# A change to a kernel

A Trainium2 kernel in Tile. Each change is traced through the code before it is run; then its result is given, and at the end why.

## The inputs

From the reference program:

~~~python
D_MODEL = 1024
BATCH = 1
SEQ = 256
DEPTH = 2
D_MIX = D_MODEL
LRU_WIDTH = D_MIX // 2
LRU_BLOCKS = 8
LRU_BLOCK_W = LRU_WIDTH // LRU_BLOCKS
LRU_C = 8.0
CONV_WIDTH = 4
CONV_PAD = (CONV_WIDTH // 2, CONV_WIDTH - 1 - CONV_WIDTH // 2)
N_HEADS = 8
N_KV_HEADS = 2
KV_GROUP = N_HEADS // N_KV_HEADS
HEAD_DIM = (D_MIX - LRU_WIDTH) // N_HEADS
ATT_WIDTH = N_HEADS * HEAD_DIM
KV_WIDTH = N_KV_HEADS * HEAD_DIM
WINDOW = 128
BLOCK = 128
N_BUCKETS = 32
MAX_DISTANCE = 128
D_FF = ((8 * D_MODEL // 3 + 255) // 256) * 256
FFN_RES = 0.5
EPS = 1e-6
NEG_INF = -1e30
D_IN = 2 * LRU_WIDTH + ATT_WIDTH + 2 * KV_WIDTH
SPLITS = (LRU_WIDTH, 2 * LRU_WIDTH, 2 * LRU_WIDTH + ATT_WIDTH, 2 * LRU_WIDTH + ATT_WIDTH + KV_WIDTH)
kernel_name = 'hymba_style_rglru_swa_macaron_encoder'
~~~

The reference program's inputs, by name, type and shape:

~~~text
x: float32 [1, 256, 1024]
ffn1_norm: float32 [2, 1024]
ffn1_w_gate: float32 [2, 1024, 2816]
ffn1_w_up: float32 [2, 1024, 2816]
ffn1_w_down: float32 [2, 2816, 1024]
mix_norm: float32 [2, 1024]
w_in: float32 [2, 1024, 1792]
conv_w: float32 [2, 4, 512]
conv_b: float32 [2, 512]
lru_w_a: float32 [2, 2, 8, 64, 64]
lru_b_a: float32 [2, 2, 512]
lru_w_x: float32 [2, 2, 8, 64, 64]
lru_b_x: float32 [2, 2, 512]
lru_lambda: float32 [2, 2, 512]
attn_sink: float32 [2, 8]
rel_bias: float32 [32, 8]
lru_out_norm: float32 [2, 512]
attn_out_norm: float32 [2, 512]
w_out: float32 [2, 1024, 1024]
ffn2_norm: float32 [2, 1024]
ffn2_w_gate: float32 [2, 1024, 2816]
ffn2_w_up: float32 [2, 1024, 2816]
ffn2_w_down: float32 [2, 2816, 1024]
final_norm: float32 [1024]
~~~

## The kernel

This version passes the check below. Parts that the changes do not touch are left out, as marked.

~~~python
import math
from contextlib import ExitStack
import concourse.bass as bass
import concourse.tile as tile
from concourse import mybir
from concourse._compat import with_exitstack
F32 = mybir.dt.float32
F32R = mybir.dt.float32r
AF = mybir.ActivationFunctionType
ALU = mybir.AluOpType
PSUM = bass.MemoryType.PSUM
DRAM = bass.MemoryType.DRAM
DEPTH = 2
DM = 1024
KD = DM // 128
DFF = 2816
NM = DFF // 128
T = 256
LW = 512
NT = LW // 128
NH = 8
NKV = 2
EPS = 1e-6
# ... lines 24 to 29 stand in the diff
@with_exitstack
def encoder_kernel(
    ctx: ExitStack,
    tc: tile.TileContext,
    x: bass.AP,
    ffn1_norm: bass.AP,
    ffn1_w_gate: bass.AP,
    ffn1_w_up: bass.AP,
# ... lines 38 to 50 left out
    attn_out_norm: bass.AP,
# ... lines 52 to 60 left out
):
    nc = tc.nc
    pe, act, dve, pool = nc.tensor, nc.scalar, nc.vector, nc.gpsimd
    def P(name, bufs, **kw):
        return ctx.enter_context(tc.tile_pool(name=name, bufs=bufs, **kw))
    const = P("const", 1)
    raw_p = P("raw", RAWS)
    ring_p = P("ring", SLOTS)
    x_p = P("xhl", 1)
    res_p = P("res", 1)
    xn_p = P("xn", 1)
    gain_p = P("gain", 1)
    h_p = P("h", 8)
# ... lines 74 to 87 stand in the diff
    def add_raw(src, shape):
        raws.append((src, shape))
        return len(raws) - 1
    def add_half(name, pieces, form):
        index[name] = len(halves)
        halves.append((name, pieces, form))
    def cols(w, c):
        return add_raw(w[:, c:c + 256].rearrange("(k p) c -> p k c", p=128), "kc")
# ... lines 96 to 101 left out
    def plan_ffn(st, wg, wu, wd):
        def down(p):
            r = rows(wd, p * 256)
            for j in range(2):
                add_half((st, "d", 2 * p + j), [(r, j)], "rc")
        for p in range(NM // 2):
            rg = cols(wg, p * 256)
            ru = cols(wu, p * 256)
            if p == 0:
                for j in range(2):
                    head_half((st, "g", j), rg, j)
                    head_half((st, "u", j), ru, j)
            else:
                for j in range(2):
                    col_half((st, "g", 2 * p + j), rg, j)
                for j in range(2):
                    col_half((st, "u", 2 * p + j), ru, j)
                down(p - 1)
        down(NM // 2 - 1)
    def plan_mix(st, wi, wo):
        def two(name, c, i):
            r = cols(wi, c)
            for j in range(2):
                col_half((st, name, i + j), r, j)
        r = cols(wi, 1536)
        for j in range(2):
            head_half((st, "kv", j), r, j)
        two("xr", 0, 0)
        two("xr", 256, 2)
        two("gt", 512, 0)
        two("gt", 768, 2)
        ra = cols(wi, 1024)
        rb = cols(wi, 1280)
        for i in range(4):
            add_half((st, "q", i), [(ra, i * 64, 0, 64), (rb, i * 64, 64, 64)], "kc")
        for p in range(4):
            r = rows(wo, p * 256)
            for j in range(2):
                add_half((st, "o", 2 * p + j), [(r, j)], "rc")
# ... lines 141 to 145 left out
    for j, (_, pieces, _) in enumerate(halves):
        for pc in pieces:
            last_use[pc[0]] = j
    raw_t = {}
    slot_t = {}
    used = set()
    state = {"raw": 0, "half": 0, "freed": 0}
    def load_raw():
        r = state["raw"]
# ... lines 155 to 157 left out
        t = raw_p.tile([128, 2048], F32, tag="raw", name="raw")
        if shape == "kc":
            v = t.rearrange("p (k c) -> p k c", k=KD)
# ... lines 161 to 163 left out
        if r < 2:
            if r == 1:
                for j in range(2):
                    for q in range(2):
                        vv, ss = raw_t[q]
                        nc.sync.dma_start(out=vv[:, 4 * j:4 * j + 4, :], in_=ss[:, 4 * j:4 * j + 4, :])
# ... lines 170 to 173 left out
        state["raw"] = r + 1
    def prep_one():
        j = state["half"]
        name, pieces, form = halves[j]
        for pc in pieces:
            while state["raw"] <= pc[0]:
                load_raw()
        wh = ring_p.tile([128, 1024], F32R, tag="wh", name="wh")
        wl = ring_p.tile([128, 1024], F32R, tag="wl", name="wl")
        for pc in pieces:
            v = raw_t[pc[0]][0]
            if form == "kc":
                _, c, d, n = pc
                src = v[:, :, c:c + n]
                h3 = wh.rearrange("p (k c) -> p k c", k=KD)[:, :, d:d + n]
                l3 = wl.rearrange("p (k c) -> p k c", k=KD)[:, :, d:d + n]
            elif form == "kh":
                src = v[:, 4 * pc[1]:4 * pc[1] + 4, :]
                h3, l3 = (w.rearrange("p (k c) -> p k c", k=4) for w in (wh, wl))
            else:
                src = v[:, pc[1], :]
                h3, l3 = wh, wl
            act.activation(out=h3, in_=src, func=AF.Copy)
            dve.tensor_sub(out=l3, in0=src, in1=h3.bitcast(F32))
        slot_t[name] = (wh, wl)
        state["half"] = j + 1
        for pc in pieces:
# ... lines 201 to 213 stand in the diff
    eye_t = const.tile([128, 128], F32, name="eye_t")
    half_t = const.tile([128, 1], F32, name="half_t")
    ones_t = const.tile([128, 1], F32, name="ones_t")
    xt = [res_p.tile([128, DM], F32, name=f"x{t}", tag=f"x{t}") for t in range(2)]
    par = const.tile([128, NT, N_ROWS], F32, name="par")
    hba = const.tile([128, NT, 4], F32, name="hba")
    hbx = const.tile([128, NT, 4], F32, name="hbx")
    s_pos = const.tile([128, NT, 4], F32, name="s_pos")
    s_neg = const.tile([128, NT, 4], F32, name="s_neg")
    bias_t = const.tile([128, NH, 384], F32, name="bias_t")
    sink_t = const.tile([128, DEPTH, NH], F32, name="sink_t")
    gw = const.tile([128, 2, 2, NT, 128], F32, name="gw")
    xr_t = const.tile([128, NT, T + 4], F32, name="xr_t")
    gains = []
    for l in range(DEPTH):
        gains += [ffn1_norm[l], mix_norm[l], ffn2_norm[l]]
    gains.append(final_norm)
    gain_t = {}
# ... lines 232 to 238 stand in the diff
            for d in range(2):
                for e in range(2):
                    pool.dma_start(
                        out=gw[64 * e:64 * e + 64, a, d, :, 64 * e:64 * e + 64],
                        in_=w[l, d].rearrange("(t e) c o -> e c t o", e=2)[e],
                    )
    def two_k(name):
        return a_p.tile([128, 512], F32, tag="a", name=name)
    def load_x(t):
        for hf in range(2):
            sl = slice(hf * 512, hf * 512 + 512)
# ... lines 250 to 255 stand in the diff
        nc.scalar.dma_start(out=eye_t, in_=eye)
        gain_t[0] = g
    def setup_params():
        rows_t = two_k("rows_t")[:N_ROWS, :]
        srcs = [(R_CONVW, conv_w.rearrange("l j c -> (l j) c")), (R_CONVB, conv_b),
                (R_BA, lru_b_a.rearrange("l d c -> (l d) c")), (R_BX, lru_b_x.rearrange("l d c -> (l d) c")),
                (R_LAM, lru_lambda.rearrange("l d c -> (l d) c")), (R_GREC, lru_out_norm)]
        for r, s in srcs:
            pool.dma_start(out=rows_t[r:r + s.shape[0], :], in_=s)
        pool.dma_start(out=sink_t, in_=attn_sink.partition_broadcast(128))
        rb = mix_p.tile([33, NH], F32, tag="rb", name="rb")
        oh = two_k("oh")[:33, :]
# ... lines 268 to 285 stand in the diff
        ld = dram.tile([NH, 512], F32, name="ld")
        lb = dram.tile([NH, 128, 512], F32, name="lb")
        pool.dma_start(out=ld[:, :], in_=line)
        pool.dma_start(out=lb[:, :, :], in_=ld[:, :].rearrange("h (o c) -> h o c", o=1).to_broadcast([NH, 128, 512]))
        base = lb[:, :, :]
        pool.dma_start(out=bias_t, in_=bass.AP(base.tensor, base.offset + 127, [[511, 128], [128 * 512, NH], [1, 384]]))
        dve.tensor_scalar(hba, par[:, :, R_BA:R_BA + 4], 0.5, None, ALU.mult)
        dve.tensor_scalar(hbx, par[:, :, R_BX:R_BX + 4], 0.5, None, ALU.mult)
        lam = par[:, :, R_LAM:R_LAM + 4]
        t = {n: mix_p.tile([128, NT, 4], F32, tag="sp_" + n, name="sp_" + n) for n in ("p", "n", "w", "w2", "y")}
        dve.tensor_scalar(t["n"], lam, -1.0, 0.0, ALU.mult, ALU.max)
        dve.tensor_scalar(t["y"], lam, 0.0, None, ALU.max)
        dve.tensor_tensor(out=t["y"], in0=t["y"], in1=t["n"], op=ALU.add)
        act.activation(out=t["y"], in_=t["y"], func=AF.Exp, scale=-1.0 / 16)
        for _ in range(4):
            dve.tensor_tensor(out=t["y"], in0=t["y"], in1=t["y"], op=ALU.mult)
        dve.tensor_scalar(t["w"], t["y"], 2.0, None, ALU.add)
        dve.reciprocal(out=t["w"], in_=t["w"])
        dve.tensor_tensor(out=t["w"], in0=t["w"], in1=t["y"], op=ALU.mult)
        dve.tensor_tensor(out=t["w2"], in0=t["w"], in1=t["w"], op=ALU.mult)
        dve.tensor_scalar(t["p"], t["w2"], 1.0 / 17, None, ALU.mult)
        for k in range(7, 0, -1):
            dve.scalar_tensor_tensor(out=t["p"], in0=t["p"], scalar=1.0 / (2 * k + 1), in1=t["w2"], op0=ALU.add, op1=ALU.mult)
        dve.scalar_tensor_tensor(out=t["p"], in0=t["p"], scalar=1.0, in1=t["w"], op0=ALU.add, op1=ALU.mult)
        dve.scalar_tensor_tensor(out=t["p"], in0=t["p"], scalar=2.0, in1=t["n"], op0=ALU.mult, op1=ALU.add)
        dve.tensor_scalar(s_pos, t["p"], 4.0, None, ALU.mult)
        dve.tensor_scalar(s_neg, t["p"], -4.0, None, ALU.mult)
    xn_t = {}
    late_setup = []
    cur = {}
    def rstd_of(ss, n):
        st = st_p.tile([128, 2], F32, tag="rstd", name="rstd")
        if n == 2:
            dve.tensor_scalar(st[:, 0:1], ss[:, 0:1], ss[:, 1:2], EPS, ALU.add, ALU.add)
        else:
# ... lines 321 to 334 stand in the diff
            dve.scalar_tensor_tensor(out=xn[:, sl], in0=xt[t][:, sl], scalar=r, in1=gain_t[gi][:, sl],
# ... lines 336 to 342 stand in the diff
    def split_T(src, t, pname, dst):
        ps = bank(pname)
        for j in range(4):
            pe.transpose(ps[:, j * 128:(j + 1) * 128], src[:, j * 128:(j + 1) * 128], eye_t)
        for src, xh, xl in dst(ps):
            act.activation(out=xh, in_=src, func=AF.Copy)
            dve.tensor_sub(out=xl, in0=src, in1=xh.bitcast(F32))
    def transposes(t):
        if t == 0:
            new_x()
        xn = xn_t.pop(t)
        ts_ = slice(t * 128, (t + 1) * 128)
        parts = []
        for hf in range(2):
            ps = bank("ab"[t])
            for j in range(4):
                k = hf * 4 + j
                pe.transpose(ps[:, j * 128:(j + 1) * 128], xn[:, k * 128:(k + 1) * 128], eye_t)
                if j % 2:
                    p3 = ps[:, (j - 1) * 128:(j + 1) * 128].rearrange("p (k c) -> p k c", k=2)
                    parts.append((p3, cur["h"][:, k - 1:k + 1, ts_], cur["l"][:, k - 1:k + 1, ts_]))
        for p3, xh, xl in parts:
            act.activation(out=xh, in_=p3, func=AF.Copy)
        for p3, xh, xl in parts:
            dve.tensor_sub(out=xl, in0=p3, in1=xh.bitcast(F32))
    def natural(outs, ws, t):
        ts_ = slice(t * 128, (t + 1) * 128)
        xh, xl = cur["h"], cur["l"]
        for p in range(2):
            for k in range(KD):
                for dst, w in zip(outs, ws):
                    wh, wl = w[k // 4]
                    c = slice((k % 4) * 256, (k % 4) * 256 + 256)
                    if p == 0:
                        pe.matmul(dst, xh[:, k, ts_], wh[:, c], start=(k == 0), stop=False)
                        pe.matmul(dst, xh[:, k, ts_], wl[:, c], start=False, stop=False)
                    else:
                        pe.matmul(dst, xl[:, k, ts_], wh[:, c], start=False, stop=(k == KD - 1))
    def proj(dst, w, t0, t1):
        wh, wl = w
        xh, xl = cur["h"], cur["l"]
        for k in range(KD):
            ks = slice(k * 128, (k + 1) * 128)
            pe.matmul(dst, wh[:, ks], xh[:, k, t0:t1], start=(k == 0), stop=False)
            pe.matmul(dst, wh[:, ks], xl[:, k, t0:t1], start=False, stop=False)
            pe.matmul(dst, wl[:, ks], xh[:, k, t0:t1], start=False, stop=(k == KD - 1))
    def stream(acc, ah, al, w, t, hfs, first, last):
        wh, wl = w
        ts_ = slice(t * 128, (t + 1) * 128)
        for hf in hfs:
            cs = slice(hf * 512, hf * 512 + 512)
# ... lines 394 to 434 stand in the diff
                    pe.transpose(ps[:, c:c + 128], hn_t[t][:, m * 128:(m + 1) * 128], eye_t)
            for m in range(2):
                split_h(m, ps[:, m * T:(m + 1) * T])
        def gated(g, u):
            th = ep_p.tile([128, T], F32, tag="th", name="th")
            hf = ep_p.tile([128, T], F32, tag="hf", name="hf")
            act.activation(out=th, in_=g, func=AF.Tanh, scale=0.5)
            dve.scalar_tensor_tensor(out=hf, in0=th, scalar=1.0, in1=g, op0=ALU.add, op1=ALU.mult)
            dve.tensor_tensor(out=hf, in0=hf, in1=u, op=ALU.mult)
            return hf
        def split_h(m, src):
            hh = h_p.tile([128, T], F32R, tag="hh", name="hh")
            hl = h_p.tile([128, T], F32R, tag="hl", name="hl")
            act.activation(out=hh, in_=src, func=AF.Copy)
            dve.tensor_sub(out=hl, in0=src, in1=hh.bitcast(F32))
# ... lines 450 to 459 stand in the diff
            ps = gu_ps.pop(m)
            split_h(m, gated(ps[:, 0:T], ps[:, T:2 * T]))
        def dn(m, t, hfs, fin):
# ... lines 463 to 469 stand in the diff
        def tail(t, part):
            ms = range(NM - TAIL, NM)
# ... lines 472 to 491 stand in the diff
                gu(m, 0, T, True)
                epilogue(m)
                if m == HEAD:
                    head_end()
                if st == (0, 0):
                    if m == 4:
                        late_setup.append(setup_params())
                    if m == 9:
                        setup_params2(*late_setup.pop())
                while nd <= m - LAG and nd < NM - TAIL and m > HEAD:
# ... lines 502 to 508 stand in the diff
        ps_x = {}
        xc_t, ge_t, a_t, yh_t, yl_t = {}, {}, {}, {}, {}
        q_t = mix_p.tile([128, NT, T], F32, tag="q", name="q_t")
        k_t = mix_p.tile([128, T], F32, tag="k", name="k_t")
        kv_t = mix_p.tile([128, 2, 256], F32, tag="kv", name="kv_t")
        w_t = [w_p.tile([128, 4, T], F32, tag="w", name="w_t") for _ in range(2)]
        i_t = mix_p.tile([128, 2 * NT, T], F32, tag="i", name="i_t")
        late = {}
# ... lines 517 to 538 stand in the diff
        def xr_pair(i):
            two("xr", i, 0, T, True, ps_x)
            two("xr", i + 1, 0, T, True, ps_x)
            act.activation(out=xr_t[:, i:i + 2, 2:2 + T],
                           in_=ps_x[i // 2].rearrange("p (i c) -> p i c", i=2), func=AF.Copy)
            conv(i)
            conv(i + 1)
        def conv(c):
            w = lambda j: par[:, c, R_CONVW + 4 * l + j:R_CONVW + 4 * l + j + 1]
            b = par[:, c, R_CONVB + l:R_CONVB + l + 1]
            o = xc_t[c] = h_p.tile([128, T], F32R, tag="hh", name="xc").bitcast(F32)
# ... lines 550 to 580 stand in the diff
            act.activation(out=g, in_=ps, func=AF.Copy)
            act.activation(out=x2, in_=ps, func=AF.Square)
            dve.tensor_scalar(x2, x2, 0.044715, 1.0, ALU.mult, ALU.add)
            dve.tensor_tensor(out=x2, in0=x2, in1=g, op=ALU.mult)
            act.activation(out=x2, in_=x2, func=AF.Tanh, scale=math.sqrt(2.0 / math.pi))
            dve.scalar_tensor_tensor(out=g, in0=x2, scalar=1.0, in1=g, op0=ALU.add, op1=ALU.mult)
        def y_rec(c):
            g = ge_t[c]
            hs = i_t[:, 2 * c, :]
            dve.tensor_tensor(out=hs, in0=hs, in1=i_t[:, 2 * c + 1, :], op=ALU.add)
            dve.scalar_tensor_tensor(out=hs, in0=hs, scalar=0.5, in1=g, op0=ALU.mult, op1=ALU.mult)
            gr = par[:, c, R_GREC + l:R_GREC + l + 1]
            yh = yh_t[c] = h_p.tile([128, T], F32R, tag="hh", name="yh")
            yl_t[c] = h_p.tile([128, T], F32R, tag="hl", name="yl")
# ... lines 595 to 601 stand in the diff
            for b in range(2):
                for e in range(2):
                    es = slice(64 * e, 64 * e + 64)
                    pe.matmul(banks[e][:, b * T:(b + 1) * T], q_t[es, i, b * 128:(b + 1) * 128], k_t[es, :],
                              start=True, stop=True)
# ... lines 607 to 613 stand in the diff
                    dve.tensor_tensor_reduce(
                        pr[e][:, b, :], banks[e][:, b * T:(b + 1) * T], bias_t[:, h, 128 * (1 - b):128 * (1 - b) + T],
                        1.0, sink_t[:, l, h:h + 1], ALU.add, ALU.max, mx[:, 2 * e + b:2 * e + b + 1])
                dve.tensor_scalar(nm[:, 2 * e:2 * e + 2], mx[:, 2 * e:2 * e + 2], -1.0, None, ALU.mult)
                for b in range(2):
                    act.activation(out=pr[e][:, b, :], in_=pr[e][:, b, :], func=AF.Exp,
                                   bias=nm[:, 2 * e + b:2 * e + b + 1], accum_out=sm[:, e, b:b + 1])
            stat[i] = (pr, nm, sm)
        den_t = mix_p.tile([128, 2, NH], F32, tag="den", name="den_t")
        po = {}
        def att_pt(i):
            pr = stat[i][0]
            for e in range(2):
                ps = bank("b")
                for kb in range(2):
                    for b in range(2):
                        c = kb * T + b * 128
                        pe.transpose(ps[:, c:c + 128], pr[e][:, b, kb * 128:(kb + 1) * 128], eye_t)
                pt = late["pt"][:, e, :]
                act.activation(out=pt, in_=ps, func=AF.Copy)
        def att_pv(i):
            _, nm, sm = stat.pop(i)
            if not po:
                for b in range(2):
                    po[b] = bank("a")
            for e in range(2):
                h = i + 4 * e
                pt = late["pt"][:, e, :]
                for b in range(2):
                    for kb in range(2):
                        c = kb * T + b * 128
                        pe.matmul(po[b][:, h * 64:(h + 1) * 64], pt[:, c:c + 128], kv_t[:, kb, 128 + e * 64:128 + (e + 1) * 64],
                                  start=(kb == 0), stop=(kb == 1))
                se = st_p.tile([128, 2], F32, tag="se", name="se")
                act.activation(out=se, in_=nm[:, 2 * e:2 * e + 2], func=AF.Exp, bias=sink_t[:, l, h:h + 1])
                dve.tensor_tensor(out=den_t[:, :, h], in0=se, in1=sm[:, e, :], op=ALU.add)
# ... lines 650 to 656 stand in the diff
            ss = st_p.tile([128, 2], F32, tag="ss", name="ss")
            act.activation(out=late["pt"][:, t, :], in_=o, func=AF.Square, scale=1.0 / math.sqrt(LW), accum_out=ss[:, 0:1])
            r = rstd_of(ss, 1)
            dve.scalar_tensor_tensor(out=o, in0=o, scalar=r, in1=ga_t, op0=ALU.mult, op1=ALU.mult)
# ... lines 661 to 670 stand in the diff
            for hf in range(2):
                sl = slice(hf * 512, hf * 512 + 512)
                dve.scalar_tensor_tensor(out=xt[t][:, sl], in0=acc_r[t][hf], scalar=rr[t], in1=xt[t][:, sl],
                                         op0=ALU.mult, op1=ALU.add)
# ... lines 675 to 790 stand in the diff
            n = s + 1
            if n == 3 * DEPTH:
                boundary(tail, evac, n, None, last=True)
                break
            stages.append(mix(n // 3) if n % 3 == 1 else ffn((n // 3, n % 3), None))
            boundary(tail, evac, n, stages[n][0])
_INS = ['x', 'ffn1_norm', 'ffn1_w_gate', 'ffn1_w_up', 'ffn1_w_down', 'mix_norm', 'w_in', 'conv_w', 'conv_b',
        'lru_w_a', 'lru_b_a', 'lru_w_x', 'lru_b_x', 'lru_lambda', 'attn_sink', 'rel_bias', 'lru_out_norm',
        'attn_out_norm', 'w_out', 'ffn2_norm', 'ffn2_w_gate', 'ffn2_w_up', 'ffn2_w_down', 'final_norm']
_OUTS = [((1, 256, 1024), 'float32')]
def _constants():
# ... lines 802 to 806 left out
    large = 8 + (np.log(nf / np.float32(8)) / np.float32(math.log(16)) * np.float32(8)).astype(np.int32)
# ... lines 808 to 814 left out
def kernel(**inputs):
# ... lines 816 to 823 left out
    for name in _INS + list(consts):
        a = _np.ascontiguousarray(consts[name] if name in consts else inputs[name])
        arrays[f"in_{name}_dram"] = a
        args.append(nc.dram_tensor(f"in_{name}_dram", a.shape, _mybir.dt.from_np(a.dtype), kind="ExternalInput").ap())
    for i, (shape, dtype) in enumerate(_OUTS):
        dt = _mybir.dt.from_np(_np.dtype(dtype))
        args.append(nc.dram_tensor(f"out_{i}_dram", shape, dt, kind="ExternalOutput").ap())
# ... lines 831 to 834 left out
~~~

## The check

Each version is built for the chip and then run in the instruction-level simulator with its race detector on. The run must end, and the outputs must be finite and agree with the reference within bounds. A version can fail by a data race, a semaphore race, a deadlock, NaN or inf, wrong values, a read of memory that it has not written, or a refusal by the build. The simulator fills memory that was never written with NaN and refuses most reads of bytes that still belong to an earlier tile. Tile gives a tile its slot at its first write; tiles of one tag take their slots in the order in which the code first writes them, while other ready work may be reordered; a deadlock over slots is found when the kernel is built.

## Change 1, to the kernel above

~~~diff
--- before.py
+++ after.py
@@ -24,6 +24,8 @@
 SLOTS = 8
 RAWS = 3
 LAG = 2
+AHEAD = 5
+FRONT = 400
 TAIL = 4
 HEAD = 2
 R_CONVW, R_CONVB, R_BA, R_BX, R_LAM, R_GREC, N_ROWS = 0, 8, 10, 14, 18, 22, 24
@@ -74,14 +76,20 @@
     ep_p = P("ep", 2)
     st_p = P("st", 3)
     mix_p = P("mix", 1)
+    pr_p = P("pr", 2)
     a_p = P("a", 4)
     w_p = P("w", 2)
     ps_a = P("ps_a", 2, space=PSUM)
     ps_b = P("ps_b", 2, space=PSUM)
-    ps_g = P("ps_g", 4, space=PSUM)
+    ps_g = P("ps_g", 2, space=PSUM)
+    ps_c = P("ps_c", 2, space=PSUM)
     dram = P("dram", 1, space=DRAM)
     def bank(pool_):
-        return {"a": ps_a, "b": ps_b, "g": ps_g}[pool_].tile([128, 512], F32, tag=pool_, name="ps_" + pool_)
+        if pool_ == "gc":
+            turn.append(turn.pop(0))
+            pool_ = turn[0]
+        return {"a": ps_a, "b": ps_b, "g": ps_g, "c": ps_c}[pool_].tile([128, 512], F32, tag=pool_, name="ps_" + pool_)
+    turn = ["c", "g"]
     halves = []
     index = {}
     raws = []
@@ -201,13 +209,15 @@
             if last_use[pc[0]] == j:
                 del raw_t[pc[0]]
                 load_raw()
-    def pump(limit=99):
-        while limit > 0 and state["half"] < len(halves):
+    def prefetch(target):
+        while state["half"] <= min(target, len(halves) - 1):
             j = state["half"]
             if j >= SLOTS and halves[j - SLOTS][0] not in used:
                 return
             prep_one()
-            limit -= 1
+    def W(*name):
+        prefetch(index[name] + AHEAD)
+        return slot_t[name]
     def done(name):
         used.add(name)
         del slot_t[name]
@@ -232,7 +242,7 @@
     def load_gain(i):
         if i < len(gains):
             g = gain_p.tile([128, DM], F32, tag="g", name="g")
-            pool.dma_start(out=g, in_=gains[i].partition_broadcast(128))
+            nc.sync.dma_start(out=g, in_=gains[i].partition_broadcast(128))
             gain_t[i] = g
     def load_gates(l):
         for a, w in ((0, lru_w_a), (1, lru_w_x)):
@@ -250,6 +260,9 @@
             nc.sync.dma_start(out=xt[t][:, sl], in_=x[0, t * 128:(t + 1) * 128, sl])
     def setup_early():
         dve.memset(half_t, -0.5)
+        dve.memset(ones_t, 1.0)
+        dve.memset(gw, 0.0)
+        dve.memset(xr_t, 0.0)
         load_x(0)
         g = gain_p.tile([128, DM], F32, tag="g", name="g")
         nc.scalar.dma_start(out=g, in_=gains[0].partition_broadcast(128))
@@ -268,18 +281,14 @@
         pool.memset(rb[32:33, :], -1e30)
         pool.dma_start(out=rb[0:32, :], in_=rel_bias)
         pool.dma_start(out=oh, in_=onehot)
-        pool.memset(ones_t, 1.0)
-        pool.memset(gw, 0.0)
-        pool.memset(xr_t, 0.0)
         load_gates(0)
-        load_gain(1)
         return rows_t, rb, oh
     def setup_params2(rows_t, rb, oh):
-        ps = bank("g")
+        ps = bank("gc")
         for c in range(NT):
             pe.transpose(ps[:, c * N_ROWS:(c + 1) * N_ROWS], rows_t[:, c * 128:(c + 1) * 128], eye_t[:N_ROWS, :N_ROWS])
         act.activation(out=par.rearrange("p a b -> p (a b)"), in_=ps[:, :NT * N_ROWS], func=AF.Copy)
-        ps = bank("g")
+        ps = bank("gc")
         pe.matmul(ps[:NH, :], rb, oh, start=True, stop=True)
         line = two_k("line")[:NH, :]
         act.activation(out=line, in_=ps[:NH, :], func=AF.Copy)
@@ -321,14 +330,17 @@
             dve.tensor_scalar(st[:, 0:1], ss[:, 0:1], EPS, None, ALU.add)
         pool.tensor_tensor(out=st[:, 1:2], in0=st[:, 0:1], in1=half_t, op=ALU.pow)
         return st[:, 1:2]
+    ss_t = {}
+    def squares(t, hf):
+        if hf == 0:
+            ss_t[t] = st_p.tile([128, 2], F32, tag="ss", name="ss")
+            xn_t[t] = xn_p.tile([128, DM], F32, tag="xn", name="xn")
+        sl = slice(hf * 512, hf * 512 + 512)
+        act.activation(out=xn_t[t][:, sl], in_=xt[t][:, sl], func=AF.Square,
+                       scale=1.0 / math.sqrt(DM), accum_out=ss_t[t][:, hf:hf + 1])
     def norm(t, gi, dst=None):
-        ss = st_p.tile([128, 2], F32, tag="ss", name="ss")
-        xn = xn_p.tile([128, DM], F32, tag="xn", name="xn")
-        for hf in range(2):
-            sl = slice(hf * 512, hf * 512 + 512)
-            act.activation(out=xn[:, sl], in_=xt[t][:, sl], func=AF.Square,
-                           scale=1.0 / math.sqrt(DM), accum_out=ss[:, hf:hf + 1])
-        r = rstd_of(ss, 2)
+        r = rstd_of(ss_t[t], 2)
+        xn = xn_t[t]
         w = 512 if dst is not None else 256
         for c in range(0, DM, w):
             sl = slice(c, c + w)
@@ -336,7 +348,6 @@
                                      op0=ALU.mult, op1=ALU.mult)
             if dst is not None:
                 nc.sync.dma_start(out=dst[:, sl], in_=xn[:, sl])
-        xn_t[t] = xn
     def new_x():
         cur["h"] = x_p.tile([128, KD, T], F32R, tag="xh", name="xh")
         cur["l"] = x_p.tile([128, KD, T], F32R, tag="xl", name="xl")
@@ -394,41 +405,48 @@
             pe.matmul(acc[hf], ah[:, ts_], wh[:, cs], start=first, stop=False)
             pe.matmul(acc[hf], ah[:, ts_], wl[:, cs], start=False, stop=False)
             pe.matmul(acc[hf], al[:, ts_], wh[:, cs], start=False, stop=last)
+    def front():
+        return tc.high_priority(offset=FRONT)
     def boundary(tail, evac, gi, head, last=False):
-        load_gain(gi)
         tail(0, 0)
-        evac(0)
-        norm(0, gi, out[0, 0:128, :] if last else None)
+        with front():
+            for hf in range(2):
+                evac(0, hf)
+                squares(0, hf)
+            norm(0, gi, out[0, 0:128, :] if last else None)
+        tail(1, 1)
+        with front():
+            evac(1, 0)
+            if not last:
+                transposes(0)
+            squares(1, 0)
+        tail(1, 2)
+        with front():
+            evac(1, 1)
+            squares(1, 1)
+            norm(1, gi, out[0, 128:256, :] if last else None)
         if last:
-            tail(1, 0)
-            evac(1)
-            norm(1, gi, out[0, 128:256, :])
             return
-        tail(1, 1)
-        transposes(0)
-        pump(2)
-        tail(1, 2)
-        evac(1)
-        norm(1, gi)
         head(0)
-        transposes(1)
+        with front():
+            transposes(1)
         head(1)
-        pump()
+        load_gain(gi + 1)
     def ffn(st, acc_done):
         gu_ps = {}
         hh_t = {}
         acc = {}
         hn_t = {}
         def head(t):
-            ps = [bank("g")[:, 0:256] for _ in range(2)]
-            natural(ps, [[slot_t[st, n, j] for j in range(2)] for n in "gu"], t)
+            ps = [bank("gc")[:, 0:256] for _ in range(2)]
+            natural(ps, [[W(st, n, j) for j in range(2)] for n in "gu"], t)
             hn_t[t] = gated(*ps)
             if t == 1:
                 for n in "gu":
                     for j in range(2):
                         done((st, n, j))
         def head_end():
-            ps = bank("g")
+            ps = bank("gc")
             for t in range(2):
                 for m in range(2):
                     c = m * T + t * 128
@@ -450,10 +468,10 @@
             hh_t[m] = (hh, hl)
         def gu(m, t0, t1, fin):
             if m not in gu_ps:
-                gu_ps[m] = bank("g")
+                gu_ps[m] = bank("gc")
             ps = gu_ps[m]
             for nm, c in (("g", 0), ("u", T)):
-                proj(ps[:, c + t0:c + t1], slot_t[st, nm, m], t0, t1)
+                proj(ps[:, c + t0:c + t1], W(st, nm, m), t0, t1)
                 if fin:
                     done((st, nm, m))
         def epilogue(m):
@@ -463,7 +481,7 @@
             if t not in acc:
                 acc[t] = [bank("ab"[t]) for _ in range(2)]
             hh, hl = hh_t[m]
-            stream(acc[t], hh, hl, slot_t[st, "d", m], t, hfs, m == 0, m == NM - 1)
+            stream(acc[t], hh, hl, W(st, "d", m), t, hfs, m == 0, m == NM - 1)
             if fin:
                 done((st, "d", m))
                 del hh_t[m]
@@ -472,20 +490,13 @@
             if part in (0, 1):
                 for m in ms:
                     dn(m, t, (0,), False)
-            if part == 0:
+            if part in (0, 2):
                 for m in ms:
                     dn(m, t, (1,), t == 1)
-            elif part == 1:
-                for m in ms[:2]:
-                    dn(m, t, (1,), t == 1)
-            else:
-                for m in ms[2:]:
-                    dn(m, t, (1,), t == 1)
-        def evac(t):
-            for hf in range(2):
-                sl = slice(hf * 512, hf * 512 + 512)
-                dve.scalar_tensor_tensor(out=xt[t][:, sl], in0=acc[t][hf], scalar=0.25, in1=xt[t][:, sl],
-                                         op0=ALU.mult, op1=ALU.add)
+        def evac(t, hf):
+            sl = slice(hf * 512, hf * 512 + 512)
+            dve.scalar_tensor_tensor(out=xt[t][:, sl], in0=acc[t][hf], scalar=0.25, in1=xt[t][:, sl],
+                                     op0=ALU.mult, op1=ALU.add)
         def body():
             nd = 0
             for m in range(HEAD, NM):
@@ -502,7 +513,6 @@
                     dn(nd, 0, (0, 1), False)
                     dn(nd, 1, (0, 1), True)
                     nd += 1
-                pump()
         return head, body, tail, evac
     def mix(l):
         st = (l, 1)
@@ -517,22 +527,22 @@
         ga_t = mix_p.tile([128, LW], F32, tag="ga", name="ga_t")
         def two(name, i, t0, t1, fin, tmp):
             if i // 2 not in tmp:
-                tmp[i // 2] = bank("g")
+                tmp[i // 2] = bank("gc")
             c = (i % 2) * T
-            proj(tmp[i // 2][:, c + t0:c + t1], slot_t[st, name, i], t0, t1)
+            proj(tmp[i // 2][:, c + t0:c + t1], W(st, name, i), t0, t1)
             if fin:
                 done((st, name, i))
         def head(t):
             if t == 0:
-                ps_x["kv"] = bank("g")
+                ps_x["kv"] = bank("gc")
             ps = ps_x["kv"]
-            natural([ps[:, t * 256:t * 256 + 256]], [[slot_t[st, "kv", j] for j in range(2)]], t)
+            natural([ps[:, t * 256:t * 256 + 256]], [[W(st, "kv", j) for j in range(2)]], t)
             if t == 1:
                 for j in range(2):
                     done((st, "kv", j))
                 act.activation(out=kv_t.rearrange("p t c -> p (t c)"), in_=ps, func=AF.Copy)
         def head_end():
-            ps = bank("g")
+            ps = bank("gc")
             for t in range(2):
                 pe.transpose(ps[:, t * 128:(t + 1) * 128], kv_t[:, t, 0:128], eye_t)
             act.activation(out=k_t, in_=ps[:, 0:T], func=AF.Copy)
@@ -550,31 +560,35 @@
             dve.tensor_scalar(o, xr_t[:, c, 0:T], w(0), b, ALU.mult, ALU.add)
             for j in range(1, 4):
                 dve.scalar_tensor_tensor(out=o, in0=xr_t[:, c, j:j + T], scalar=w(j), in1=o, op0=ALU.mult, op1=ALU.add)
-        def lru_gate(c, d):
-            ps = bank("g")
-            for a in range(2):
-                pe.matmul(ps[:, a * T:(a + 1) * T], gw[:, a, d, c, :], xc_t[c], start=True, stop=True)
-            n = c * 2 + d
-            pc = 2 * l + d
-            if d == 0:
-                a_t[c] = two_k("a_t").rearrange("p (d c) -> p d c", d=2)
-            w, i, a = w_t[n // 4][:, n % 4, :], i_t[:, n, :], a_t[c][:, d, :]
-            act.activation(out=w, in_=ps[:, 0:T], func=AF.Tanh, scale=0.5, bias=hba[:, c, pc:pc + 1])
-            act.activation(out=i, in_=ps[:, T:2 * T], func=AF.Tanh, scale=0.5, bias=hbx[:, c, pc:pc + 1])
-            act.activation(out=a, in_=w, func=AF.Exp, scale=s_neg[:, c, pc:pc + 1], bias=s_neg[:, c, pc:pc + 1])
-            act.activation(out=w, in_=w, func=AF.Tanh, scale=s_pos[:, c, pc:pc + 1], bias=s_pos[:, c, pc:pc + 1])
-            a2 = ep_p.tile([128, T], F32, tag="hf", name="a2")
-            act.activation(out=a2, in_=a, func=AF.Square)
-            dve.scalar_tensor_tensor(out=w, in0=a2, scalar=1.0, in1=w, op0=ALU.add, op1=ALU.mult)
-            dve.scalar_tensor_tensor(out=i, in0=i, scalar=1.0, in1=xc_t[c], op0=ALU.add, op1=ALU.mult)
-        def lru_scan(c, d):
-            n = c * 2 + d
-            w, i, a = w_t[n // 4][:, n % 4, :], i_t[:, n, :], a_t[c][:, d, :]
-            dve.scalar_tensor_tensor(out=i, in0=i, scalar=0.5, in1=w, op0=ALU.mult, op1=ALU.mult)
-            if d == 0:
-                dve.tensor_tensor_scan(i, a, i, 0.0, ALU.mult, ALU.add)
-            else:
-                dve.tensor_tensor_scan(i[:, ::-1], a[:, ::-1], i[:, ::-1], 0.0, ALU.mult, ALU.add)
+        def lru_gate(c):
+            a_t[c] = a_p.tile([128, 2, T], F32, tag="a", name="a_t")
+            w2, i2 = w_t[c // 2][:, 2 * (c % 2):2 * (c % 2) + 2, :], i_t[:, 2 * c:2 * c + 2, :]
+            if "a2" not in late:
+                late["a2"] = xn_p.tile([128, DM], F32, tag="xn", name="a2").rearrange("p (e d c) -> p e d c", e=2, d=2)
+            a2 = late["a2"][:, c % 2]
+            pss = [bank("gc") for _ in range(2)]
+            for d in range(2):
+                for a in range(2):
+                    pe.matmul(pss[d][:, a * T:(a + 1) * T], gw[:, a, d, c, :], xc_t[c], start=True, stop=True)
+            for d in range(2):
+                pc = 2 * l + d
+                ps, w, i, a = pss[d], w2[:, d, :], i2[:, d, :], a_t[c][:, d, :]
+                act.activation(out=w, in_=ps[:, 0:T], func=AF.Tanh, scale=0.5, bias=hba[:, c, pc:pc + 1])
+                act.activation(out=i, in_=ps[:, T:2 * T], func=AF.Tanh, scale=0.5, bias=hbx[:, c, pc:pc + 1])
+                act.activation(out=a, in_=w, func=AF.Exp, scale=s_neg[:, c, pc:pc + 1], bias=s_neg[:, c, pc:pc + 1])
+                act.activation(out=w, in_=w, func=AF.Tanh, scale=s_pos[:, c, pc:pc + 1], bias=s_pos[:, c, pc:pc + 1])
+            act.activation(out=a2, in_=a_t[c], func=AF.Square)
+            dve.scalar_tensor_tensor(out=w2, in0=a2, scalar=1.0, in1=w2, op0=ALU.add, op1=ALU.mult)
+            dve.scalar_tensor_tensor(out=i2, in0=i2, scalar=1.0,
+                                     in1=xc_t[c].rearrange("p (o c) -> p o c", o=1).to_broadcast([128, 2, T]),
+                                     op0=ALU.add, op1=ALU.mult)
+        def lru_scan(c):
+            w2, i2 = w_t[c // 2][:, 2 * (c % 2):2 * (c % 2) + 2, :], i_t[:, 2 * c:2 * c + 2, :]
+            dve.scalar_tensor_tensor(out=i2, in0=i2, scalar=0.5, in1=w2, op0=ALU.mult, op1=ALU.mult)
+            a, i = a_t[c][:, 0, :], i2[:, 0, :]
+            dve.tensor_tensor_scan(i, a, i, 0.0, ALU.mult, ALU.add)
+            a, i = a_t[c][:, 1, :], i2[:, 1, :]
+            dve.tensor_tensor_scan(i[:, ::-1], a[:, ::-1], i[:, ::-1], 0.0, ALU.mult, ALU.add)
         def gelu(c, ps):
             x2 = ep_p.tile([128, T], F32, tag="th", name="x2")
             g = ge_t[c] = h_p.tile([128, T], F32R, tag="hl", name="ge").bitcast(F32)
@@ -595,7 +609,13 @@
             act.activation(out=yh, in_=hs, func=AF.Copy, scale=gr)
             dve.scalar_tensor_tensor(out=yl_t[c], in0=hs, scalar=gr, in1=yh.bitcast(F32),
                                      op0=ALU.mult, op1=ALU.subtract)
-            act.activation(out=late["sq"][:, c, :], in_=hs, func=AF.Square, scale=1.0 / math.sqrt(LW))
+            if c % 2:
+                sq = late["sq"]
+                hp = i_t.rearrange("p (c d) t -> p c d t", d=2)[:, c - 1:c + 1, 0, :]
+                act.activation(out=sq[:, c - 1:c + 1, :], in_=hp, func=AF.Square, scale=1.0 / math.sqrt(LW))
+            if c == 3:
+                dve.tensor_tensor(out=sq[:, 0:2, :], in0=sq[:, 0:2, :], in1=sq[:, 2:4, :], op=ALU.add)
+                dve.tensor_tensor(out=sq[:, 0, :], in0=sq[:, 0, :], in1=sq[:, 1, :], op=ALU.add)
         stat = {}
         def att_logits(i):
             banks = [bank("g") for _ in range(2)]
@@ -607,7 +627,7 @@
             mx = st_p.tile([128, 4], F32, tag="mx", name="mx")
             nm = st_p.tile([128, 4], F32, tag="nm", name="nm")
             sm = st_p.tile([128, 2, 2], F32, tag="sm", name="sm")
-            pr = [two_k("pr").rearrange("p (b c) -> p b c", b=2) for _ in range(2)]
+            pr = [pr_p.tile([128, 2, T], F32, tag=f"pr{e}", name="pr") for e in range(2)]
             for e in range(2):
                 h = i + 4 * e
                 for b in range(2):
@@ -650,7 +670,7 @@
         def att_norm(t):
             rc = st_p.tile([128, NH, 1], F32, tag="rc", name="rc")
             dve.reciprocal(out=rc[:, :, 0], in_=den_t[:, t, :])
-            o = two_k("o")
+            o = late["o"][:, t, :]
             dve.tensor_tensor(out=o.rearrange("p (h d) -> p h d", h=NH),
                               in0=po[t].rearrange("p (h d) -> p h d", h=NH),
                               in1=rc.to_broadcast([128, NH, 64]), op=ALU.mult)
@@ -661,10 +681,11 @@
             return o
         acc_r, acc_a = {}, {}
         rr = {}
-        def rec(t):
-            acc_r[t] = [bank("g") for _ in range(2)]
-            for k in range(4):
-                stream(acc_r[t], yh_t[k], yl_t[k], slot_t[st, "o", k], t, (0, 1), k == 0, k == 3)
+        def rec(t, ks):
+            if t not in acc_r:
+                acc_r[t] = [bank("cg"[t]) for _ in range(2)]
+            for k in ks:
+                stream(acc_r[t], yh_t[k], yl_t[k], W(st, "o", k), t, (0, 1), k == 0, k == 3)
                 if t == 1:
                     done((st, "o", k))
         def rec_evac(t):
@@ -675,116 +696,106 @@
         def rec_stats():
             for t in range(2):
                 ps = bank("b")
-                for c in range(NT):
-                    pe.matmul(ps[:, 0:1], late["sq"][:, c, t * 128:(t + 1) * 128], ones_t, start=(c == 0), stop=(c == NT - 1))
+                pe.matmul(ps[:, 0:1], late["sq"][:, 0, t * 128:(t + 1) * 128], ones_t, start=True, stop=True)
                 rr[t] = rstd_of(ps, 1)
         def att_mm(k, t, hfs, fin):
             if t not in acc_a:
                 acc_a[t] = [bank("ab"[t]) for _ in range(2)]
-            stream(acc_a[t], yh_t[4 + k], yl_t[4 + k], slot_t[st, "o", 4 + k], t, hfs, k == 0, k == 3)
+            stream(acc_a[t], yh_t[4 + k], yl_t[4 + k], W(st, "o", 4 + k), t, hfs, k == 0, k == 3)
             if fin:
                 done((st, "o", 4 + k))
         def tail(t, part):
             if part in (0, 1):
                 for k in range(4):
                     att_mm(k, t, (0,), False)
-            if part == 0:
+            if part in (0, 2):
                 for k in range(4):
                     att_mm(k, t, (1,), t == 1)
-            elif part == 1:
-                for k in range(2):
-                    att_mm(k, t, (1,), t == 1)
-            else:
-                for k in range(2, 4):
-                    att_mm(k, t, (1,), t == 1)
-        def evac(t):
-            for hf in range(2):
-                sl = slice(hf * 512, hf * 512 + 512)
-                dve.tensor_tensor(out=xt[t][:, sl], in0=acc_a[t][hf], in1=xt[t][:, sl], op=ALU.add)
+        def evac(t, hf):
+            sl = slice(hf * 512, hf * 512 + 512)
+            dve.tensor_tensor(out=xt[t][:, sl], in0=acc_a[t][hf], in1=xt[t][:, sl], op=ALU.add)
         def body():
-            pool.dma_start(out=ga_t, in_=attn_out_norm[l].partition_broadcast(128))
+            nc.sync.dma_start(out=ga_t, in_=attn_out_norm[l].partition_broadcast(128))
             g_ps, q_ps = {}, {}
             def gate(i):
                 two("gt", i, 0, T, True, g_ps)
                 if i % 2:
                     for j in (i - 1, i):
                         gelu(j, g_ps[i // 2][:, (j % 2) * T:(j % 2 + 1) * T])
-                pump()
             def q(i):
                 two("q", i, 0, T, True, q_ps)
                 if i % 2:
                     act.activation(out=q_t[:, i - 1:i + 1, :], in_=q_ps[i // 2].rearrange("p (i c) -> p i c", i=2),
                                    func=AF.Copy, scale=0.125)
-                pump()
-            def lru(c):
-                for d in range(2):
-                    lru_gate(c, d)
             xr_pair(0)
             head_end()
-            pump()
             xr_pair(2)
-            pump()
             gate(0)
+            lru_gate(0)
             gate(1)
-            lru(0)
+            lru_gate(1)
+            q(0)
             gate(2)
-            lru(1)
+            lru_gate(2)
+            q(1)
             gate(3)
-            lru(2)
-            q(0)
-            lru(3)
-            q(1)
+            lru_gate(3)
             for w in w_t:
                 act.activation(out=w, in_=w, func=AF.Sqrt)
             if l == 0:
                 load_gates(1)
-            for c in range(2):
-                for d in range(2):
-                    lru_scan(c, d)
+            q(2)
             att_logits(0)
-            q(2)
             q(3)
-            for c in range(2, 4):
-                for d in range(2):
-                    lru_scan(c, d)
-            att_logits(1)
-            late["sq"] = w_p.tile([128, 4, T], F32, tag="w", name="sq")
-            late["pt"] = w_p.tile([128, 4, T], F32, tag="w", name="pt").rearrange("p (e a) c -> p e (a c)", e=2)
+            for c in range(NT):
+                lru_scan(c)
+            t_h = x_p.tile([128, KD, T], F32R, tag="xh", name="t_h").bitcast(F32)
+            t_l = x_p.tile([128, KD, T], F32R, tag="xl", name="t_l").bitcast(F32)
+            late["sq"] = t_h[:, 0:4, :]
+            late["pt"] = t_h[:, 4:8, :].rearrange("p (e a) c -> p e (a c)", e=2)
+            late["o"] = t_l[:, 0:4, :].rearrange("p (e a) c -> p e (a c)", e=2)
             for i in range(4):
                 att_pt(i)
-                if i < 2:
-                    att_logits(i + 2)
+                if i < 3:
+                    att_logits(i + 1)
                 y_rec(i)
+                rec(0, [i])
                 att_pv(i)
             rec_stats()
-            rec(0)
+            rec_evac(0)
+            rec(1, range(2))
             o0 = att_norm(0)
-            rec_evac(0)
-            rec(1)
             o1 = att_norm(1)
-            rec_evac(1)
             for k in range(4, 8):
                 yh_t[k] = h_p.tile([128, T], F32R, tag="hh", name="yh")
                 yl_t[k] = h_p.tile([128, T], F32R, tag="hl", name="yl")
-            for t, o in ((0, o0), (1, o1)):
+            def o_split(t, o):
                 ts_ = slice(t * 128, (t + 1) * 128)
                 split_T(o, t, "b", lambda ps: [
                     (ps[:, j * 128:(j + 1) * 128], yh_t[4 + j][:, ts_], yl_t[4 + j][:, ts_]) for j in range(4)])
-            pump()
+            o_split(0, o0)
+            rec(1, range(2, 4))
+            o_split(1, o1)
+            rec_evac(1)
         return head, body, tail, evac
     with tc.manual_schedule(engines={mybir.EngineType.PE, mybir.EngineType.SP, mybir.EngineType.Pool}):
         setup_early()
         for _ in range(RAWS):
             load_raw()
         stages = [ffn((0, 0), None)]
-        norm(0, 0)
-        transposes(0)
-        norm(1, 0)
-        pump(4)
+        with front():
+            for hf in range(2):
+                squares(0, hf)
+            norm(0, 0)
+            transposes(0)
+            for hf in range(2):
+                squares(1, hf)
+            norm(1, 0)
         stages[0][0](0)
-        transposes(1)
+        with front():
+            transposes(1)
         stages[0][0](1)
-        pump()
+        load_gain(1)
         for s in range(3 * DEPTH):
             _, body, tail, evac = stages[s]
             body()
~~~

### Trace

1. The diff, hunk by hunk.
- Constants: `AHEAD`, `FRONT` appear.
- Pools: `pr_p` (2 buffers) is added, `ps_g` shrinks from 4 banks to 2, and `ps_c` with 2 banks is added. `bank("gc")` alternates tags through `turn`.
- `pump` becomes `prefetch`/`W`. It touches the ring tags `wh`, `wl` and the raw slots.
- Gain loads move to SP. The memsets of `ones_t`, `gw`, `xr_t` move to `setup_early` on VectorE.
- `setup_params2` takes two "gc" banks.
- `norm` splits into `squares` and `norm`, on tags `ss`, `xn`. `boundary` is reordered under `front()`.
- ffn: head, head_end and gu use "gc"; tail parts and per-half `evac` change.
- mix: `two`, head, head_end use "gc". `lru_gate` takes two banks per block and an `xn` tile for `a2`. `lru_scan` is batched.
- `y_rec` sums squares in `sq`; `pr` moves to `pr_p`; `o`, `pt`, `sq` move onto `xh`/`xl` tiles. `rec` uses `"cg"[t]`; the order in `body` changes.
- The start sequence changes.

2. PSUM total: a 2 + b 2 + g 2 + c 2 = 8 banks, which is exactly the 8 that the Trainium skill's PSUM page gives per partition. It fits.

3. Ring: does `prefetch` always supply what `W` reads? In mix, the halves are kv 0-1, xr 2-5, gt 6-9, q 10-13, o 14-21. `q(0)` asks for up to 15. Half 15 needs half 7 (gt1) used, and `gate(1)` ran before. `q(1)` asks for 16, which needs half 8 (gt2), used by `gate(2)`. The last, half 21, needs half 13 (q3), which is used before the attention loop ends. Eight slots hold o0..o7. `done` on o0 comes in `rec(1, range(2))`. No lookup is missing.

4. SP order: each raw load waits only for preps written earlier in the code, and those wait for matmuls of halves already in `used`. `load_gain(gi + 1)` follows `norm(1, gi)`, the last reader of the single gain buffer. No wait points forward here.

5. `xn`, one buffer: at a boundary `squares(0,0)` makes it, `transposes(0)` reads it, and `squares(1,0)` makes the next. `transposes(1)` reads that before the body, where `lru_gate(0)` takes the slot for `a2`: 1024 columns viewed as 2 x 2 x 256. Its last use is `lru_gate(3)`, ahead of the next `squares(0,0)`. The order is sound.

6. `t_h`, `t_l` reuse `xh`, `xl` once `q(3)`, the last `proj`, has read `cur`. `sq` is blocks 0-3, `pt` blocks 4-7, `o` blocks 0-3 of `t_l`. `y_rec(1)` writes sq 0-1, `y_rec(3)` writes sq 2-3, and the adds fold all four into block 0, which `rec_stats` multiplies by `ones_t`. `hp` picks rows 2(c-1) and 2c of `i_t`, both final by then. The sum over 512 channels is preserved, and every byte read has been written.

7. Memsets: `gw` is zeroed before `load_gates(0)` writes its diagonal blocks; `xr_t` is zeroed and `ones_t` is set to 1.0 before use. All are VectorE writes to SBUF.

8. The "gc" rotation. `turn = ["c", "g"]`; the first call pops "c" to the back and `pool_ = turn[0]` gives "g". So odd calls give g and even calls give c. Calls in ffn (0,0):
- head(0), head(1): two each, calls 1-4.
- gu for m = 2..21: 20 calls.
- head_end at m = 2: 1 call.
- setup_params2 at m = 9: 2 calls.
Total 27. Within it, each `gu_ps` bank is released by `epilogue(m)` before much else is taken, so four banks suffice.

9. mix(0) continues:
- kv head: 28 (c).
- xr_pair(0): 29. head_end: 30. xr_pair(2): 31.
- gate(0): 32 (c), held to gate(1). lru_gate(0): 33 g, 34 c. The c pool then holds two, which fits.
- lru_gate(1): 35, 36.
- q(0): 37 (g), held to q(1). gate(2): 38 (c), held to gate(3). lru_gate(2): 39 g, 40 c. Both pools hold two, which fits.
- lru_gate(3): 41, 42.
- q(2): 43, odd, so tag g. It is `q_ps[1]`.

10. Is `q_ps[1]` free before the next user of g? The printed order is `q(2)`, `att_logits(0)`, `q(3)`. In `q(i)` the reading activation runs only `if i % 2`, so the tile allocated at `q(2)` gets its last matmuls and its read at `q(3)`. It stays live through `att_logits(0)`, which does `banks = [bank("g") for _ in range(2)]`, with both from a pool of 2.

11. PE order by hand in `att_logits(0)`: b=0,e=0 first-writes `banks[0]` and takes the second g slot. b=0,e=1 first-writes `banks[1]` and needs a third. One slot is held by `q_ps[1]` until the activation after `q(3)`'s matmuls. The other is held by `banks[0]`, which still awaits the b=1 matmul and the `tensor_tensor_reduce` reads. Both releases depend on PE instructions written later.

12. Can PE run `q(3)` early? `tc.manual_schedule(engines={PE, SP, Pool})` names PE, so PE keeps the written order. `front()` does not surround this part. The c pool has free banks, but the tag is fixed at "g". The wait is circular.

13. Recheck of the parity, since all depends on it. Mix makes kv 1 + xr 2 + head_end 1 + gate 2 + lru_gate 8 + q 2 = 16 calls, with q(2) the sixteenth: 27 + 16 = 43. The neighbouring helpers `gated`, `conv`, `gelu`, `rstd_of` take no bank; `transposes` and `split_T` use a or b. For layer 1: 43 + 25 + 25 = 93, and 93 + 16 = 109, odd as well. The count stands, and both layers meet it. In the earlier code g had four banks and `att_logits(0)` came before `q(2)`, so the overlap did not exist.

14. Remaining places: `rec(0, [i])` holds both c banks while later logits use g, then `rec(1)` takes g after `att_logits(3)` is read. `po` holds a, with `att_pt` on b. Tag `hh` needs 4 xc + 4 yh = 8, and the four extra `yh` reuse xc slots. Nothing further blocks there.

15. Weighing: numerics and initialisation trace clean. The expected failure is the slot cycle on tag g in mix(0), at the first write of `banks[1]` in `att_logits(0)`. It holds on every schedule that keeps PE order, and should be reported while the kernel is built.

Verdict before the run: it deadlocks (chance of passing: 8 in 100).

### Result

The version deadlocked.

~~~text
DeadlockException: Deadlock detected!
Tile ps_g_2792 (needed by I-2794, InstMatmult from kernel.py::625) is waiting for a slot of tag 'g' of pool 'ps_g' (bufs=2); all of that tag's slots are held by ps_g_2760, ps_g_2791.
Tile t_h_2853 (needed by I-2963, InstActivation from kernel.py::615) is waiting for a slot of tag 'xh' of pool 'xhl' (bufs=1); all of that tag's slots are held by xh_2186.
Tile wh_3027 (needed by I-3029, InstActivation from kernel.py::204) is waiting for a slot of tag 'wh' (without tag= or offset=, a tile's tag is its name) of pool 'ring' (bufs=8); all of that tag's slots are held by wh_2576, wh_2586, wh_2590, wh_2663, wh_2761, wh_2812, wh_2896, wh_2964.
Tile raw_3031 (needed by I-3032, InstDMACopy from kernel.py::181) is waiting for a slot of tag 'raw' (without tag= or offset=, a tile's tag is its name) of pool 'raw' (bufs=3); all of that tag's slots are held by raw_2594, raw_2765, raw_2900.
If the tiles on a line above must be live at the same time, raise bufs= for their tag or give some of them another tag.
  line 842, in kernel: with _tile.TileContext(nc) as tc:
~~~

## Trying a fix

Step 11 found it: `ps_g_2792` is `banks[1]`, `ps_g_2760` is `q_ps[1]` and `ps_g_2791` is `banks[0]`; the xh, wh and raw lines wait behind them. The pair `q(2)`, `q(3)` must not straddle `att_logits(0)`; placing the logits first keeps projections behind them.

~~~diff
--- before.py
+++ after.py
@@ -745,6 +745,6 @@
             if l == 0:
                 load_gates(1)
+            att_logits(0)
             q(2)
-            att_logits(0)
             q(3)
             for c in range(NT):
~~~

Both g banks are free once the readers of `q_ps[0]` and `lru_gate(3)` finish, and `att_logits(0)` reads only q blocks already written. `q(2)` then waits for VectorE reductions that need no later TensorE work. The bank count and tag parity stay unchanged. A second fault behind the first, perhaps in the reuse of xh and xl or in the new order of the attention loop, is the remaining risk. Chance of passing: 85 in 100.

The patched version passed the check.

The pass confirms that putting `att_logits(0)` first clears the cycle; the patched version was not run on a chip. The patch cures the fault for the check. It gives up `q(2)` ahead of the logits, and `q(2)` now waits for a bank they release. In the try, "must not straddle" is too strong: a `q(2)` bank under tag "c" would also break the cycle.

## Why change 1 failed

The rule comes from the code and the message: where a queue keeps its written order, a tag's slots must cover all tiles that are live at once along it. A bank filled over two calls counts as live through whatever is written between them. Before change 1 these lines were safe twice over: `att_logits(0)` ran before `q(2)`, and tag g had four banks.

On a chip. The build stops while the instructions are being ordered, so no program exists and nothing reaches a chip.

The trace in hindsight. The forecast was right. Steps 10 to 12 decided it, resting on the count in steps 8, 9 and 13. Recounted: 4 + 20 + 1 + 2 = 27 calls, then 1 + 2 + 1 + 2 + 8 + 2 = 16, so call 43 and tag g. Step 12 rests on the printed `manual_schedule` call, which names PE, and the message agrees with it: `q_ps[1]` still holds its slot. The claim in step 13 that layer 1 meets it too, at call 109, was not shown, since the build stopped at the first cycle. Steps 3 to 7 and 14 are borne out only as far as the patched version, which keeps those parts, passed. No second fault showed.

To carry over. When a change splits a PSUM pool into smaller tags or rotates between them, and moves work between two calls that share one bank, count the rotation to find that bank's tag. Then add the banks of the same tag that the inserted work keeps live at once before the bank's read, and compare the sum with the tag's slots.
